# A change to a kernel

A Trainium2 kernel in Tile for eight cores. Each change is traced through the code before it is run; then its result is given, and at the end why.

## The inputs

From the reference program:

~~~python
D_MODEL = 1024
BATCH = 1
SEQ = 512
DEPTH = 2
CHUNK = 64
N_MIXERS = 4
Q_BLOCK = 128
EPS = 1e-6
SUBLN_EPS = 1e-5
NEG = -1e30
N_BUCKETS = 32
MAX_DISTANCE = 128
N_ATT_HEADS = 8
DA_HEADS = N_ATT_HEADS
DA_DIM = D_MODEL // (2 * DA_HEADS)
DA_VDIM = 2 * DA_DIM
CONV_WIDTH = 31
SA_HEADS = N_ATT_HEADS
SA_DIM = D_MODEL // SA_HEADS
SA_LATENT = 256
IDX_HEADS = 8
IDX_DIM = 64
TOPK_MAX = 256
SA_QBLOCK = 64
SA_IN = D_MODEL + SA_LATENT + IDX_HEADS * IDX_DIM + IDX_DIM + IDX_HEADS
SG_CHUNK = 128
SG_WIDTH = 2 * D_MODEL
SG_GROUPS = 8
FFN_DIM = 2816
FFN_CONV = 3
kernel_name = "hybrid_streaming_interleaved_trunk"
~~~

The reference program's inputs, by name, type and shape, before any split over the cores:

~~~text
x: bfloat16 [1, 512, 1024]
c: bfloat16 [1, 1024]
rel_table: bfloat16 [32, 8]
ada_w: bfloat16 [2, 1024, 6144]
ada_b: bfloat16 [2, 6144]
norm_g: bfloat16 [2, 2, 1024]
final_g: bfloat16 [1024]
da_w_in: bfloat16 [1, 1024, 3072]
da_lam: bfloat16 [1, 4, 64]
da_subln_g: bfloat16 [1, 128]
da_w_out: bfloat16 [1, 1024, 1024]
cv_w_pw1: bfloat16 [1, 1024, 2048]
cv_b_pw1: bfloat16 [1, 2048]
cv_w_dw: bfloat16 [1, 31, 1024]
cv_b_dw: bfloat16 [1, 1024]
cv_ln_g: bfloat16 [1, 1024]
cv_ln_b: bfloat16 [1, 1024]
cv_w_pw2: bfloat16 [1, 1024, 1024]
cv_b_pw2: bfloat16 [1, 1024]
sa_w_in: bfloat16 [0, 1024, 1864]
sa_kv_g: bfloat16 [0, 256]
sa_w_uk: bfloat16 [0, 256, 8, 128]
sa_w_uv: bfloat16 [0, 256, 8, 128]
sa_w_out: bfloat16 [0, 1024, 1024]
sg_w_in: bfloat16 [0, 1024, 4096]
sg_b_in: bfloat16 [0, 4096]
sg_ln_g: bfloat16 [0, 2048]
sg_ln_b: bfloat16 [0, 2048]
sg_w_s: bfloat16 [0, 8, 128, 128]
sg_b_s: bfloat16 [0, 8, 128]
sg_w_out: bfloat16 [0, 2048, 1024]
sg_b_out: bfloat16 [0, 1024]
ff_w_up: bfloat16 [2, 1024, 5632]
ff_w_dw: bfloat16 [2, 3, 5632]
ff_b_dw: bfloat16 [2, 5632]
ff_w_down: bfloat16 [2, 2816, 1024]
~~~

## The kernel

This version passes the check below. Parts that the changes do not touch are left out, as marked.

~~~python
import numpy as np
import concourse.bass as bass
from concourse import mybir
BF = mybir.dt.bfloat16
F32 = mybir.dt.float32
I32 = mybir.dt.int32
F16 = mybir.dt.float16
ACTF = mybir.ActivationFunctionType
OP = mybir.AluOpType
AX = mybir.AxisListType
GROUPS = [list(range(8))]
NEG = -1e30
LAM0 = 0.2
MW = (128, 128, 96)
def input_shard_spec():
    e = ("core_a", "core_b", "hbm")
    return {
        "rel_table": (None, e),
        "ff_w_down": (None, e, None),
        "cv_w_dw": (None, None, e),
        "cv_b_dw": (None, e),
    }
def _onehot():
    rel = np.arange(-511, 129)
    n = np.abs(rel)
    large = np.full_like(n, 8)
    for i, t in enumerate((12, 16, 23, 32, 46, 64, 91)):
        large = np.where(n >= t, 9 + i, large)
    b = np.where(n < 8, n, large) + np.where(rel > 0, 16, 0)
    oh = np.zeros((32, 640), np.float32)
    oh[b, np.arange(640)] = 1.0
    return oh
RS = 0.38420359
def kernel(tc, ins, outs):
# ... lines 35 to 39 left out
    fv_dram = nc.dram_tensor("fv_scratch", [1, 640], BF)
    eng = {mybir.EngineType.PE, mybir.EngineType.Activation, mybir.EngineType.DVE, mybir.EngineType.SP, mybir.EngineType.Pool}
    with tc.sbuf_pool(name="wp", bufs=1) as wp, tc.sbuf_pool(name="work", bufs=2) as sp, \
            tc.psum_pool(name="ps", bufs=5) as pp, tc.psum_pool(name="po", bufs=1) as pop, \
            tc.psum_pool(name="pb", bufs=2) as pbp, tc.manual_schedule(engines=eng):
        def load(dst, src):
            nc.sync.dma_start(out=dst, in_=src)
        def psum():
            return pp.tile([128, 512], F32, name="ps")
        def psumb(dt=BF):
            return pbp.tile([128, 1024], dt, name="pb")
        def bc(ap, n):
            return ap.unsqueeze(2).to_broadcast([ap.shape[0], ap.shape[1], n])
        def bck(ap):
            return ap.unsqueeze(1).to_broadcast([128, 8, ap.shape[1]])
        V_AB, V_NG, NV1 = 0, 12, 44
        abrow = wp.tile([12, 128], BF, name="abrow")
        ngrow = wp.tile([32, 128], BF, name="ngrow")
        crow = wp.tile([8, 128], BF, name="crow")
        load(crow[:], ins["c"][0].rearrange("(k p) -> k p", p=128))
        xt = wp.tile([128, 4, 1024], BF, name="xt")
        def load_x(i):
            load(xt[:, i], ins["x"][0, 128 * i:128 * i + 128])
        load_x(0)
        load_x(1)
        ada = [wp.tile([128, 8, 3, 256], BF, name=f"ada{l}") for l in range(2)]
        def load_ada(l, jj, k0):
            load(ada[l][:, k0:k0 + 4, jj, :],
                 ins["ada_w"][l, 128 * k0:128 * k0 + 512, bass.ds(pid * 256 + 2048 * jj, 256)]
                 .rearrange("(k p) c -> p k c", p=128))
# ... lines 70 to 74 left out
        tabc = wp.tile([32, 1], BF, name="tabc")
        oh = wp.tile([32, 640], BF, name="oh")
        win = wp.tile([128, 3, 8, 128], BF, name="win")
        def load_win(j, k0):
            load(win[:, j, k0:k0 + 4, :],
                 ins["da_w_in"][0, 128 * k0:128 * k0 + 512, bass.ds(pid * 128 + 1024 * j, 128)]
                 .rearrange("(k p) c -> p k c", p=128))
# ... lines 82 to 85 left out
        vrow2 = wp.tile([NV2, 128], BF, name="vrow2")
        sgrow = wp.tile([1, 128], BF, name="sgrow")
        lamr = wp.tile([128, 4, 64], BF, name="lamr")
        xo_row = wp.tile([64, 1024], BF, name="xo_row")
        drow = wp.tile([8, 2, 352], BF, name="drow")
        cwr = wp.tile([31, 128], BF, name="cwr")
        bm = wp.tile([128, 512], BF, name="bm")
        wout = wp.tile([128, 8, 1024], BF, name="wout")
        def load_bm():
            load(bm[:], bass.AP(fv_dram, 0, [[1, 128], [1, 512]]))
# ... lines 96 to 107 left out
            def one():
                if small:
                    load(*small.pop(0))
# ... lines 111 to 123 left out
        wup, wdn = [], []
        def ff_loads(l):
            up = wp.tile([128, 8, 2, 352], BF, name=f"wup{l}", tag=("wup0", "wout")[l])
            dn = wp.tile([128, 3, 1024], BF, name=f"wdn{l}", tag=("wdn0", "win")[l])
# ... lines 128 to 138 left out
        def pw2_loads():
            return [(pw2[0:1, r, 0:2], pw2[:, r], ins["cv_w_pw2"][0, 128 * r:128 * r + 128]) for r in range(8)]
        def batch(loads, n):
            nc.vector.memset(loads[0][0], 0.0)
            for _ in range(n):
                _, d, s_ = loads.pop(0)
                load(d, s_)
        pw1 = wp.tile([128, 8, 2, 128], BF, name="pw1")
        pw2 = wp.tile([128, 8, 1024], BF, name="pw2")
        def load_rest1():
            nc.vector.memset(ada[1][0:1, 0, 0, 0:2], 0.0)
            for jj in range(3):
                for k0 in (0, 4):
                    load_ada(1, jj, k0)
        def load_pw1():
            nc.vector.memset(pw1[0:1, 0, 0, 0:2], 0.0)
            for g in range(2):
                load(pw1[:, :, g], ins["cv_w_pw1"][0, :, bass.ds(pid * 128 + 1024 * g, 128)].rearrange("(k p) c -> p k c", p=128))
        warm = wp.tile([128, 256], BF, name="warm")
        nc.vector.memset(warm[:], 0.0)
        ident = wp.tile([128, 128], BF, name="ident")
        nc.gpsimd.memset(ident[:], 0.0)
        nc.gpsimd.affine_select(out=ident[:], in_=ident[:], compare_op=OP.not_equal, fill=1.0, base=0,
                                pattern=[[-1, 128]], channel_multiplier=1)
        identf = wp.tile([128, 128], F32, name="identf")
        nc.vector.tensor_copy(identf[:], ident[:])
        identh = wp.tile([128, 128], F16, name="identh")
        nc.vector.tensor_copy(identh[:], ident[:])
        nc.gpsimd.dma_start(out=tabc[:], in_=ins["rel_table"][:, :])
        nc.gpsimd.dma_start(out=oh[:], in_=oh_dram[:, :])
        nc.gpsimd.dma_start(out=ngrow[:], in_=ins["norm_g"][:, :, :].rearrange("l n (k p) -> (l n k) p", p=128))
        nc.gpsimd.dma_start(out=lamr[:], in_=ins["da_lam"][0].partition_broadcast(128))
        nc.gpsimd.dma_start(out=sgrow[:], in_=ins["da_subln_g"][:, :])
        anti = wp.tile([128, 128], BF, name="anti")
        nc.gpsimd.memset(anti[:], 0.0)
        nc.gpsimd.affine_select(out=anti[:], in_=anti[:], compare_op=OP.not_equal, fill=1.0, base=-127,
                                pattern=[[1, 128]], channel_multiplier=1)
        ones = wp.tile([128, 128], BF, name="ones")
# ... lines 177 to 179 left out
        epsr = wp.tile([128, 32], BF, name="epsr")
# ... lines 181 to 183 left out
        mhalf = wp.tile([128, 2], F32, name="mhalf")
        nc.vector.memset(mhalf[:], -0.5)
        def rpow(ms):
            r = sp.tile([128, 2], F32, name="rpow")
            nc.gpsimd.tensor_tensor(out=r[:], in0=ms, in1=mhalf[:], op=OP.pow)
            return r
        def warm_pe(n):
            if n == 0:
                return
            ps = psum()
            for _ in range(n):
                nc.tensor.matmul(ps[:, 0:256], warm[:, 0:128], warm[:], start=True, stop=True)
        warm_pe(7)
        pv = psumb()
        nc.tensor.transpose(pv[:, 0:8], crow[:], ident[:8, :8])
        cT = wp.tile([128, 8], F32, name="cT")
        nc.vector.tensor_copy(cT[:], pv[:, 0:8])
        cth = wp.tile([128, 8], F32, name="cth")
        nc.scalar.activation(cth[:], cT[:], ACTF.Tanh, scale=0.5)
        nc.vector.scalar_tensor_tensor(out=cth[:], in0=cth[:], scalar=1.0, in1=cT[:], op0=OP.add, op1=OP.mult)
        cact = wp.tile([128, 8], F16, name="cact")
        nc.vector.tensor_scalar(out=cact[:], in0=cth[:], scalar1=0.5, scalar2=None, op0=OP.mult)
        warm_pe(10)
        vT = wp.tile([128, NV1], F32, name="vT")
        def ab_cols():
            pv = psumb()
            nc.tensor.transpose(pv[:, 0:12], abrow[:], ident[:12, :12])
            nc.vector.tensor_copy(vT[:, 0:12], pv[:, 0:12])
        def ng_cols():
            pv = psumb()
            nc.tensor.transpose(pv[:, 0:32], ngrow[:], ident[:32, :32])
            nc.vector.tensor_scalar(out=vT[:, V_NG:NV1], in0=pv[:, 0:32], scalar1=RS, scalar2=None, op0=OP.mult)
        mods = {}
        def allgather(mine, every, pat, stream):
            with tc.collective(replica_groups=GROUPS, shared_outs=[every], sems=1, stream=stream) as cc:
                (r,) = cc.sems
                inc = cc.remote_dma_broadcast_einops(every, mine, remote_sem=r, repeat=pat)
                cc.wait_inc(r, inc, acquire=[every])
        cur = []
        def send_in(cc, sems, mine, every, **pat):
            incs = [cc.remote_dma_broadcast_einops(e, m, remote_sem=r, **pat) for r, m, e in zip(sems, mine, every)]
            for r, i, e in zip(sems, incs, every):
                cc.wait_inc(r, i, acquire=[e])
        class shared:
            def __init__(self, outs, n, stream):
                self.cm = tc.collective(replica_groups=GROUPS, shared_outs=outs, sems=n, stream=stream)
            def __enter__(self):
                cc = self.cm.__enter__()
                cur.append((cc, list(cc.sems)))
            def __exit__(self, *a):
                cur.pop()
                return self.cm.__exit__(*a)
        def allgather2(mine, every, pat, stream):
            n = len(mine)
            if cur:
                cc, sems = cur[-1]
                send_in(cc, [sems.pop(0) for _ in range(n)], mine, every, repeat=pat)
                return
            with tc.collective(replica_groups=GROUPS, shared_outs=every, sems=n, stream=stream) as cc:
                send_in(cc, cc.sems, mine, every, repeat=pat)
        def alltoall(mine, every, pat, stream):
            if cur:
                cc, sems = cur[-1]
                send_in(cc, [sems.pop(0)], [mine], [every], rearrange=pat)
                return
            with tc.collective(replica_groups=GROUPS, shared_outs=[every], sems=1, stream=stream) as cc:
                (r,) = cc.sems
                inc = cc.remote_dma_broadcast_einops(every, mine, remote_sem=r, rearrange=pat)
                cc.wait_inc(r, inc, acquire=[every])
        def ada_part(l, jjs, tag):
            n = len(jjs)
            ps = psum()
            for i, jj in enumerate(jjs):
                for a in range(2):
                    c0 = 2 * i + a
                    for k in range(8):
                        nc.tensor.matmul(ps[:, c0:c0 + 1], ada[l][:, k, jj, 128 * a:128 * a + 128], cact[:, k:k + 1],
                                         start=(k == 0), stop=(k == 7))
            return lambda: ada_send(l, jjs, tag, ps)
        def ada_send(l, jjs, tag, ps):
            n = len(jjs)
            mine = wp.tile([128, n, 2], F32, name=f"am{tag}")
            bias = vT[:, V_AB:V_AB + 12].rearrange("p (a x) -> p x a", a=2)[:, 3 * l + jjs[0]:3 * l + jjs[0] + n]
            nc.vector.tensor_tensor(out=mine[:], in0=ps[:, 0:2 * n].rearrange("p (j c) -> p j c", c=2), in1=bias, op=OP.add)
            ev = wp.tile([128, n, 16], F32, name=f"ae{tag}")
            allgather(mine[:], ev[:].rearrange("p j (r c) -> p j r c", c=2), "R p j c -> S p j R c", "ada")
            for i, jj in enumerate(jjs):
                mods[(l, 2 * jj)] = ev[:, i, 0:8]
                mods[(l, 2 * jj + 1)] = ev[:, i, 8:16]
        def gain(l, which):
            sc = mods[(l, 1 if which == 0 else 4)]
            a = wp.tile([128, 8], F32, name=f"gain{l}{which}")
            o = V_NG + (l * 2 + which) * 8
            nc.vector.scalar_tensor_tensor(out=a[:], in0=sc, scalar=1.0, in1=vT[:, o:o + 8], op0=OP.add, op1=OP.mult)
            return a[:]
        def rsq_steps(ms, n):
            y0 = sp.tile([128, n], F32, name=f"rs_y{n}")
            t = sp.tile([128, n], F32, name=f"rs_t{n}")
            v = sp.tile([128, n], F32, name=f"rs_v{n}")
            stt = nc.vector.scalar_tensor_tensor
            tt = nc.vector.tensor_tensor
            return v, [
                lambda: nc.vector.tensor_scalar(out=y0[:].bitcast(I32), in0=ms.bitcast(I32), scalar1=-0.5, scalar2=1597403007.0,
                                                op0=OP.mult, op1=OP.add),
                lambda: tt(out=t[:], in0=y0[:], in1=y0[:], op=OP.mult),
                lambda: tt(out=t[:], in0=t[:], in1=ms, op=OP.mult),
                lambda: stt(out=v[:], in0=t[:], scalar=-3.30390914, in1=t[:], op0=OP.add, op1=OP.mult),
                lambda: stt(out=v[:], in0=v[:], scalar=4.90667284, in1=y0[:], op0=OP.add, op1=OP.mult),
            ]
        def run(steps, fill=None):
            for st in steps:
                st()
                if fill:
                    fill.pop(0)()
            while fill:
                fill.pop(0)()
        def rsq(ms, n, fill=None):
            v, steps = rsq_steps(ms, n)
            run(steps[:1])
            run(steps[1:], fill)
            return v
        xo = [wp.tile([128, 8, 32], F32, name=f"xo{h}") for h in range(2)]
        def new_ht(nm):
            t = [wp.tile([128, 8, 258], F16, name=f"ht{nm}{h}", tag=f"ht{h}", bufs=2) for h in range(2)]
            nc.gpsimd.memset(t[0][:, :, 0:2], 0.0)
            return t
        xsq = {}
        def x_sq_a(h):
            ssq = wp.tile([128, 2], F32, name=f"xssq{h}")
            xsq[h] = ssq
            scr = sp.tile([128, 1024], BF, name="xscr", bufs=2)
            nc.scalar.activation(scr[:], xt[:, 2 * h], ACTF.Square, accum_out=ssq[:, 0:1])
            scr2 = sp.tile([128, 1024], BF, name="xscr", bufs=2)
            nc.vector.scalar_tensor_tensor(out=scr2[:], in0=xt[:, 2 * h + 1], scalar=1.0, in1=xt[:, 2 * h + 1],
                                           op0=OP.mult, op1=OP.mult, accum_out=ssq[:, 1:2])
        def x_sq_p():
            ssq = wp.tile([128, 2], F32, name="xssq1")
            xsq[1] = ssq
            scr = sp.tile([128, 1024], BF, name="xscr", bufs=2)
            nc.scalar.activation(scr[:], xt[:, 2], ACTF.Square, accum_out=ssq[:, 0:1])
        def x_sq_d():
            scr2 = sp.tile([128, 1024], BF, name="xscr", bufs=2)
            nc.vector.scalar_tensor_tensor(out=scr2[:], in0=xt[:, 3], scalar=1.0, in1=xt[:, 3],
                                           op0=OP.mult, op1=OP.mult, accum_out=xsq[1][:, 1:2])
        def x_sq_b(h, fill=()):
            ms = wp.tile([128, 2], F32, name=f"xms{h}")
            nc.vector.tensor_scalar(out=ms[:], in0=xsq[h][:], scalar1=1.0 / 1024, scalar2=1e-6, op0=OP.mult, op1=OP.add)
            r = rpow(ms[:])
            for f in fill:
                f()
            dgr = wp.tile([128, 2, 128], F16, name=f"dgr{h}")
            for i in range(2):
                nc.vector.tensor_scalar(out=dgr[:, i], in0=identh[:], scalar1=r[:, i:i + 1], scalar2=1.0 / RS,
                                        op0=OP.mult, op1=OP.mult)
            return dgr
        def x_tr(h, dgr):
            pss = []
            for kk in range(4):
                ps = psum()
                for k in range(2):
                    for i in range(2):
                        nc.tensor.matmul(ps[:, 256 * k + 128 * i:256 * k + 128 * i + 128],
                                         xt[:, 2 * h + i, 128 * (2 * kk + k):128 * (2 * kk + k) + 128], dgr[:, i],
                                         start=True, stop=True)
                pss.append(ps)
            return pss
        def x_ev(h, pss, ht, a1, s1, Ks=(0, 1, 2, 3, 4, 5, 6, 7)):
            for K in Ks:
                src = pss[K // 2][:, 256 * (K % 2):256 * (K % 2) + 256]
                dst = ht[h][:, K, 2:258]
                if K // 2 % 2 == 0:
                    nc.vector.tensor_scalar(out=dst, in0=src, scalar1=a1[:, K:K + 1], scalar2=s1[:, K:K + 1], op0=OP.mult, op1=OP.add)
                else:
                    nc.scalar.activation(dst, src, ACTF.Identity, bias=s1[:, K:K + 1], scale=a1[:, K:K + 1])
        qT = wp.tile([128, 512], F16, name="qT")
        kT = wp.tile([128, 512], F16, name="kT")
        vv = wp.tile([128, 4, 128], BF, name="vv")
        def qkv(h, ht, parts="qkv"):
            ht, o = ht[h], 2
            if "q" in parts:
                pq = psum()
                for k in range(8):
                    nc.tensor.matmul(pq[:, 0:256], win[:, 0, k], ht[:, k, o:o + 256], start=(k == 0), stop=(k == 7))
                nc.vector.tensor_scalar(out=qT[:, 256 * h:256 * h + 256], in0=pq[:, 0:256], scalar1=0.125, scalar2=None, op0=OP.mult)
            if "k" in parts:
                pk = psum()
                for k in range(8):
                    nc.tensor.matmul(pk[:, 0:256], win[:, 1, k], ht[:, k, o:o + 256], start=(k == 0), stop=(k == 7))
                nc.scalar.copy(kT[:, 256 * h:256 * h + 256], pk[:, 0:256])
            if "v" in parts:
                pvv = psum()
                for i in range(2):
                    for k in range(8):
# ... lines 377 to 379 left out
        oT = [wp.tile([128, 256], BF, name=f"oT{h}") for h in range(2)]
        oR = [wp.tile([128, 8, 32], BF, name=f"oR{h}") for h in range(2)]
        att = {}
        opsum = {}
        def lg(i):
            w = 128 * (i + 1)
            ps = [psum()[:, 0:w], psum()[:, 0:w]]
            for m in range(2):
                nc.tensor.matmul(ps[m], anti[:], bm[:, 384 - 128 * i:512], start=True, stop=False)
                nc.tensor.matmul(ps[m], qT[64 * m:64 * m + 64, 128 * i:128 * i + 128], kT[64 * m:64 * m + 64, 0:w],
                                 start=False, stop=True)
            sm = sp.tile([128, 2], F32, name="sm")
            nm = sp.tile([128, 2], F32, name="nm")
            es = []
            for m in range(2):
                nc.vector.tensor_reduce(out=nm[:, m:m + 1], in_=ps[m], axis=AX.X, op=OP.max, negate=True)
                e = sp.tile([128, 512], F16, name=f"e{m}")
                nc.scalar.activation(e[:, 0:w], ps[m], ACTF.Exp, bias=nm[:, m:m + 1], accum_out=sm[:, m:m + 1])
                es.append(e)
            att[i] = (es, sm)
        def sm2_parts(i):
# ... lines 401 to 403 left out
            def a():
                rs = sp.tile([128, 2], F32, name="rs")
                st["rs"] = rs
                nc.vector.reciprocal(rs[:], sm[:])
            def b():
                rs = st["rs"]
                nc.vector.tensor_tensor(out=rs[:, 1:2], in0=rs[:, 1:2], in1=nlam[:], op=OP.mult)
                p1 = sp.tile([128, 512], F16, name="p1")
                st["p1"] = p1
                nc.vector.tensor_scalar(out=p1[:, 0:w], in0=es[0][:, 0:w], scalar1=rs[:, 0:1], scalar2=None, op0=OP.mult)
            def c():
                p = sp.tile([128, 512], F16, name="p")
                nc.vector.scalar_tensor_tensor(out=p[:, 0:w], in0=es[1][:, 0:w], scalar=st["rs"][:, 1:2], in1=st["p1"][:, 0:w],
                                               op0=OP.mult, op1=OP.add)
                att[i] = p
            return [a, b, c]
        def sm2(i):
            for f in sm2_parts(i):
                f()
        def tp(i, wn=0):
            h, ii = i // 2, i % 2
            w = 128 * (i + 1)
            p = att[i]
            if ii == 0:
                opsum[h] = (pop.tile([128, 512], F32, name="po"), sp.tile([128, 2], F32, name="ossq"))
            ops, ossq = opsum[h]
            pb = psumb(F16)
            for kb in range(i + 1):
                nc.tensor.transpose(pb[:, 128 * kb:128 * kb + 128], p[:, 128 * kb:128 * kb + 128], identh[:])
            pT = sp.tile([128, 512], F16, name="pT")
            nc.scalar.copy(pT[:, 0:w], pb[:, 0:w])
            warm_pe(wn)
            for kb in range(i + 1):
                nc.tensor.matmul(ops[:, 128 * ii:128 * ii + 128], pT[:, 128 * kb:128 * kb + 128], vv[:, kb],
                                 start=(kb == 0), stop=(kb == i))
            scr = sp.tile([128, 128], BF, name="oscr")
            nc.scalar.activation(scr[:], ops[:, 128 * ii:128 * ii + 128], ACTF.Square, accum_out=ossq[:, ii:ii + 1])
        def subln(h, fill=None):
            ops, ossq = opsum[h]
            ms = sp.tile([128, 2], F32, name="oms")
            nc.vector.tensor_scalar(out=ms[:], in0=ossq[:], scalar1=1.0 / 128, scalar2=1e-5, op0=OP.mult, op1=OP.add)
            r = rpow(ms[:])
            for f in fill or ():
                f()
            on = sp.tile([128, 2, 128], F16, name="on")
            for ii in range(2):
                nc.vector.tensor_scalar(out=on[:, ii], in0=ops[:, 128 * ii:128 * ii + 128], scalar1=r[:, ii:ii + 1],
                                        scalar2=1.0 / RS, op0=OP.mult, op1=OP.mult)
            att["on"] = on
        def o_send(h):
            on = att["on"]
            pb = psumb(F16)
            for ii in range(2):
                nc.tensor.transpose(pb[:, 128 * ii:128 * ii + 128], on[:, ii], identh[:])
            nc.vector.tensor_scalar(out=oT[h][:], in0=pb[:, 0:256], scalar1=sg8[:, 0:1], scalar2=None, op0=OP.mult)
            alltoall(oT[h][:].rearrange("p (s j) -> p s j", s=8), oR[h][:], "R p S j -> S p R j", f"s{h}")
        def proj_tok(w, rhs, g, h):
            proj_ev(proj_mm(w, rhs), g, h)
        def proj_mm(w, rhs):
            ps = psum()
            for m in range(8):
                for r in range(8):
                    nc.tensor.matmul(ps[:, 32 * m:32 * m + 32], w[:, r, 128 * m:128 * m + 128], rhs[:, r],
                                     start=(r == 0), stop=(r == 7))
            return ps
        def proj_ev(ps, g, h):
            t = sp.tile([128, 8, 32], F32, name="rt")
            nc.vector.tensor_tensor(out=t[:], in0=ps[:, 0:256].rearrange("p (m j) -> p m j", m=8), in1=bc(g, 32), op=OP.mult)
            nc.vector.tensor_tensor(out=xo[h][:], in0=xo[h][:], in1=t[:], op=OP.add)
        nst = {}
        def norm_a(h, a):
            xa = sp.tile([128, 8, 32], F32, name="xa")
            nc.gpsimd.tensor_tensor(out=xa[:], in0=xo[h][:], in1=bc(a, 32), op=OP.mult)
            sq = sp.tile([128, 8, 32], BF, name="sq")
            nc.scalar.activation(sq[:], xo[h][:], ACTF.Square)
            nst[h] = (xa, sq)
        def norm_steps(h, s, dt=F16):
            xa, sq = nst[h]
            ps = psum()
            nc.tensor.matmul(ps[:, 0:32], ones[:], epsr[:], start=True, stop=False)
            for k in range(8):
                nc.tensor.matmul(ps[:, 0:32], ones[:], sq[:, k], start=False, stop=(k == 7))
            r, steps = rsq_steps(ps[:, 0:32], 32)
            dst = sp.tile([128, 8, 32], dt, name="hm")
            if s is None:
                steps.append(lambda: nc.vector.tensor_tensor(out=dst[:], in0=xa[:], in1=bck(r[:]), op=OP.mult))
            else:
                steps.append(lambda: nc.vector.tensor_tensor(out=xa[:], in0=xa[:], in1=bck(r[:]), op=OP.mult))
                steps.append(lambda: nc.vector.tensor_tensor(out=dst[:], in0=xa[:], in1=bc(s, 32), op=OP.add))
            return dst, steps
        def norm_b(h, s, name, dt=F16, fill=None):
            dst, steps = norm_steps(h, s, dt)
            run(steps[:1])
            run(steps[1:], fill)
            return dst
        def gather(h, s, ht, name, fill=None):
            run(gather_steps(h, s, ht, name), fill)
        def ht_halves(ht, h):
            return [ht[h][:, k:k + 4, 2:258].rearrange("p k (r j) -> p k r j", r=8) for k in (0, 4)]
        def gather_steps(h, s, ht, name):
            hm, steps = norm_steps(h, None if name == "B" else s)
            def send():
                if h == 1 and name != "B":
                    nc.gpsimd.tensor_copy(ht[1][:, :, 0:2], ht[0][:, :, 256:258])
                allgather2([hm[:, k:k + 4] for k in (0, 4)], ht_halves(ht, h),
                           "R p k j -> S p k R j", f"s{h}")
            return steps + [send]
        dT = wp.tile([128, 6, 8], F32, name="dT")
        cvs = {}
        def up(h, l, ht, q, defer=False, late=False):
            m, g = q // 2, q % 2
            mw = MW[m]
            if q == 0:
                cvs[("hid", h)] = wp.tile([128, 3, 256], BF, name=f"hid{h}")
            ps = psum()
            for k in range(8):
                nc.tensor.matmul(ps[:mw, 0:258], wup[l][:, k, g, 128 * m:128 * m + mw], ht[h][:, k, :],
                                 start=(k == 0), stop=(k == 7))
            t = sp.tile([128, 256], F32, name=f"cvt{g}")
            def fa():
                nc.scalar.activation(t[:mw], ps[:mw, 2:258], ACTF.Identity, bias=dT[:mw, q, 6 + l:7 + l],
                                     scale=dT[:mw, q, 3 * l + 2:3 * l + 3])
            if not late:
                fa()
            def f1():
                nc.vector.scalar_tensor_tensor(out=t[:mw], in0=ps[:mw, 1:257], scalar=dT[:mw, q, 3 * l + 1:3 * l + 2],
                                               in1=t[:mw], op0=OP.mult, op1=OP.add)
            def f2():
                o = sp.tile([128, 256], BF, name=f"cvo{g}")
                nc.vector.scalar_tensor_tensor(out=o[:mw], in0=ps[:mw, 0:256], scalar=dT[:mw, q, 3 * l:3 * l + 1],
                                               in1=t[:mw], op0=OP.mult, op1=OP.add)
                cvs[(h, q)] = o
            if late:
                return [fa, f1, f2]
            if defer:
                return [f1, f2]
            f1()
            f2()
        def silu(h, m):
            mw = MW[m]
            sg = sp.tile([128, 256], BF, name="sg")
            nc.scalar.activation(sg[:mw], cvs[(h, 2 * m)][:mw], ACTF.Silu)
            cvs[("sg", h, m)] = sg
        def hmul(h, m, pool=False):
            mw = MW[m]
            (nc.gpsimd if pool else nc.vector).tensor_tensor(out=cvs[("hid", h)][:mw, m], in0=cvs[("sg", h, m)][:mw], in1=cvs[(h, 2 * m + 1)][:mw], op=OP.mult)
        def down(h, l, g, part):
            hid = cvs[("hid", h)]
            if part == 0:
                cvs[("dn", h)] = ([psum() for _ in range(4)] if h and l else
                                  [pbp.tile([128, 512], F32, name="pb"), pbp.tile([128, 512], F32, name="pb"),
                                   pop.tile([128, 512], F32, name="po"), psum()])
                for m in range(8):
                    for kt in range(2):
                        nc.tensor.matmul(cvs[("dn", h)][m // 2][:, 256 * (m % 2):256 * (m % 2) + 256],
                                         wdn[l][:MW[kt], kt, 128 * m:128 * m + 128], hid[:MW[kt], kt],
                                         start=(kt == 0 and m % 2 == 0), stop=False)
                return
            pds = [wp.tile([128, 4, 256], BF, name=f"pd{h}{i}") for i in range(2)]
# ... lines 563 to 569 left out
        def new_rv(l, h):
            rvs = [wp.tile([128, 8, 128], BF, name=f"rv{l}{h}{i}", tag=f"rv{h}{i}") for i in range(2)]
            cvs[("rv", h)] = rvs
            return [r[:] for r in rvs]
        def down_ev(cc, sems, h, l, g, pds, rvs):
            hid = cvs[("hid", h)]
            for m in range(8):
                ps = cvs[("dn", h)][m // 2][:, 256 * (m % 2):256 * (m % 2) + 256]
                if m % 2 == 0:
                    for b in range(2):
                        nc.tensor.matmul(cvs[("dn", h)][m // 2][:, 256 * b:256 * b + 256],
                                         wdn[l][:MW[2], 2, 128 * (m + b):128 * (m + b) + 128],
                                         hid[:MW[2], 2], start=False, stop=(b == 1))
                dst = pds[m // 4][:, m % 4, :]
                if m // 2 % 2 == 0:
                    nc.vector.tensor_scalar(out=dst, in0=ps, scalar1=g[:, m:m + 1], scalar2=None, op0=OP.mult)
                else:
                    nc.scalar.activation(dst, ps, ACTF.Copy, scale=g[:, m:m + 1])
                if m % 4 == 3:
                    i = m // 4
                    send_in(cc, [sems.pop(0)], [pds[i][:].rearrange("p m (s j) -> p m s j", s=8)],
                            [rvs[i][:].rearrange("p r (m j) -> p r m j", m=4)], rearrange="R p m S j -> S p R m j")
        def sum_rv(h, a):
            rvs = cvs[("rv", h)]
            ps = psum()
            for i in range(2):
                for r in range(8):
                    nc.tensor.matmul(ps[:, 128 * i:128 * i + 128], ident[:], rvs[i][:, r], start=(r == 0), stop=(r == 7))
            nc.vector.tensor_tensor(out=xo[h][:], in0=ps[:, 0:256].rearrange("p (m j) -> p m j", m=8), in1=xo[h][:], op=OP.add)
            if a is not None:
                norm_a(h, a)
        def ups(h, l, ht, ms, flush=True):
            for m in ms:
                up(h, l, ht, 2 * m)
                if ("pend", h) in cvs:
                    hmul(h, cvs.pop(("pend", h)))
                up(h, l, ht, 2 * m + 1)
                silu(h, m)
                cvs[("pend", h)] = m
            if flush:
                hmul(h, cvs.pop(("pend", h)))
        gb = wp.tile([128, 542], BF, name="gb")
        cR = [wp.tile([128, 8, 32], BF, name=f"cR{h}") for h in range(2)]
        def conf_up(h, ht, mid=None):
            ht, o = ht[h], 2
            pa, pg = psum(), psum()
            for k in range(8):
                nc.tensor.matmul(pg[:, 0:256], pw1[:, k, 1], ht[:, k, o:o + 256], start=(k == 0), stop=(k == 7))
            if mid:
                mid[0]()
            t = sp.tile([128, 256], F32, name="glt", tag="cvt0")
            nc.scalar.activation(t[:], pg[:, 0:256], ACTF.Tanh, bias=cbias[:, 1:2], scale=0.5)
            for k in range(8):
                if k == 4 and mid:
                    mid[1]()
                nc.tensor.matmul(pa[:, 0:256], pw1[:, k, 0], ht[:, k, o:o + 256], start=(k == 0), stop=(k == 7))
            return [
                lambda: nc.vector.tensor_scalar(out=t[:], in0=t[:], scalar1=1.0, scalar2=None, op0=OP.add),
                lambda: nc.vector.scalar_tensor_tensor(out=gb[:, 30 + 256 * h:286 + 256 * h], in0=pa[:, 0:256],
                                                       scalar=cbias[:, 0:1], in1=t[:], op0=OP.add, op1=OP.mult),
            ]
        def conv(h, t0, t1, defer=False):
            if t0 == 0:
                cvs[("pc", h)] = pop.tile([128, 512], F32, name="po")
            pc = cvs[("pc", h)]
            for tap in range(t0, t1):
                nc.tensor.matmul(pc[:, 0:256], dg[:, tap], gb[:, 256 * h + tap:256 * h + tap + 256], start=(tap == 0), stop=(tap == 30))
            if t1 < 31:
                return
            cb = wp.tile([128, 256], BF, name=f"cb{h}")
            def tail():
                nc.vector.tensor_scalar(out=cb[:], in0=pc[:, 0:256], scalar1=vT2[:, V_BD:V_BD + 1], scalar2=None, op0=OP.add)
                conv_send(h, cb)
            if defer:
                return tail
            tail()
        def conv_send(h, cb):
            alltoall(cb[:].rearrange("p (s j) -> p s j", s=8), cR[h][:], "R p S j -> S p R j", f"s{h}")
        def add_pbg(h):
            nc.vector.tensor_tensor(out=xo[h][:], in0=xo[h][:], in1=bc(pbg[:], 32), op=OP.add)
        def ln_mm(h):
            sq = sp.tile([128, 8, 32], BF, name="sq")
            ps, ps2 = psum(), psum()
            xc = sp.tile([128, 8, 32], F32, name="xc")
            m2 = sp.tile([128, 32], F32, name="mu")
            xg = sp.tile([128, 8, 32], F32, name="xa")
            va = sp.tile([128, 32], F32, name="va")
            cvs[("ln", h)] = (xg, va)
            def mean():
                nc.scalar.activation(sq[:], cR[h][:], ACTF.Square)
                for k in range(8):
                    nc.tensor.matmul(ps[:, 0:32], ones[:], cR[h][:, k], start=(k == 0), stop=(k == 7))
                nc.scalar.activation(m2[:], ps[:, 0:32], ACTF.Square)
                nc.vector.tensor_tensor(out=xc[:], in0=cR[h][:], in1=bck(ps[:, 0:32]), op=OP.subtract)
                nc.gpsimd.tensor_tensor(out=xg[:], in0=xc[:], in1=bc(vT2[:, V_LG:V_LG + 8], 32), op=OP.mult)
            def var():
                for k in range(8):
                    nc.tensor.matmul(ps2[:, 0:32], ones[:], sq[:, k], start=(k == 0), stop=(k == 7))
            return mean, var, ps2, m2
        def ln_va(h, ps2, m2):
            va = cvs[("ln", h)][1]
            nc.vector.scalar_tensor_tensor(out=va[:], in0=ps2[:, 0:32], scalar=1e-6, in1=m2[:], op0=OP.add, op1=OP.subtract)
            nc.vector.tensor_scalar(out=va[:], in0=va[:], scalar1=1e-6, scalar2=None, op0=OP.max)
        def ln(h, fill=None):
            xg, va = cvs[("ln", h)]
            r, steps = rsq_steps(va[:], 32)
            steps.append(lambda: nc.vector.tensor_tensor(out=xg[:], in0=xg[:], in1=bck(r[:]), op=OP.mult))
            run(steps, fill)
            nc.vector.tensor_tensor(out=xg[:], in0=xg[:], in1=bc(vT2[:, V_LB:V_LB + 8], 32), op=OP.add)
            si = sp.tile([128, 8, 32], BF, name="si")
            nc.scalar.activation(si[:], xg[:], ACTF.Silu)
            cvs[("si", h)] = si
        def finish_steps(h):
            hf, steps = norm_steps(h, None, BF)
            cvs[("hf", h)] = hf
            return steps
        def finish_b(h):
            hf = cvs[("hf", h)]
            pb = psumb()
            for k in range(8):
                nc.tensor.transpose(pb[:32, 128 * k:128 * k + 128], hf[:, k], ident[:])
            fos = [wp.tile([32, 512], BF, name=f"fo{h}{i}") for i in range(2)]
            nc.vector.tensor_copy(fos[0][:], pb[:32, 0:512])
            nc.scalar.copy(fos[1][:], pb[:32, 512:1024])
            finish_c(h, fos)
        def new_fr(h, n):
            w = 1024 // n
            cvs[("fr", h)] = [wp.tile([32, 8, w], BF, name=f"fr{h}{i}", tag=(("pw2", "pw1"), ("ada0", "ada1", "oh", "bm"))[h][i])
                              for i in range(n)]
            return cvs[("fr", h)]
        def finish_c(h, fos):
            n = len(fos)
            w = 1024 // n
            frs = cvs.get(("fr", h)) or new_fr(h, n)
            allgather2([f[:] for f in fos], [f[:] for f in frs], "R p f -> S p R f", f"s{h}")
            for i in range(n):
                q = (nc.sync, nc.scalar)[i % 2 if h else 0]
                q.dma_start(out=out[0, 256 * h:256 * h + 256, w * i:w * i + w].rearrange("(r j) c -> j r c", r=8),
                            in_=frs[i][:])
        def finish_last():
            rvs = cvs[("rv", 1)]
            sq = [sp.tile([128, 4, 32], BF, name=f"fsq{i}") for i in range(2)]
            xg = [sp.tile([128, 4, 32], F32, name=f"fxg{i}") for i in range(2)]
            pt = []
            sums = []
            for i in range(2):
                ps = psum()
                for r in range(8):
                    nc.tensor.matmul(ps[:, 0:128], ident[:], rvs[i][:, r], start=(r == 0), stop=(r == 7))
                sums.append(ps)
                x = xo[1][:, 4 * i:4 * i + 4]
                nc.vector.tensor_tensor(out=x, in0=ps[:, 0:128].rearrange("p (m j) -> p m j", m=4), in1=x, op=OP.add)
                nc.vector.tensor_tensor(out=xg[i][:], in0=x, in1=bc(fg[:, 4 * i:4 * i + 4], 32), op=OP.mult)
                nc.scalar.activation(sq[i][:], x, ACTF.Square)
            po = pop.tile([128, 512], F32, name="po")
            for q in range(2):
                pt.append(psum())
                for k in (2 * q, 2 * q + 1):
                    nc.tensor.transpose(pt[q][:32, 128 * (k % 2):128 * (k % 2) + 128], xg[0][:, k], identf[:])
            for k in range(8):
                nc.tensor.matmul(po[:32, 0:1], sq[k // 4][:, k % 4], ones[:, 0:1], start=(k == 0), stop=(k == 7))
            for q in range(2, 4):
                pt.append(psum())
                for k in (2 * q, 2 * q + 1):
                    nc.tensor.transpose(pt[q][:32, 128 * (k % 2):128 * (k % 2) + 128], xg[1][:, k - 4], identf[:])
            ms = sp.tile([32, 1], F32, name="fms")
            nc.vector.tensor_scalar(out=ms[:], in0=po[:32, 0:1], scalar1=1e-6, scalar2=None, op0=OP.add)
            r = sp.tile([32, 1], F32, name="fr_r")
            nc.gpsimd.tensor_tensor(out=r[:], in0=ms[:], in1=mhalf[:32, 0:1], op=OP.pow)
            rr = sp.tile([32, 1], F32, name="fr_s")
            nc.vector.tensor_scalar(out=rr[:], in0=r[:], scalar1=1.0 / RS, scalar2=None, op0=OP.mult)
            fos = [wp.tile([32, 256], BF, name=f"fo1{i}") for i in range(4)]
            for q in range(4):
                if q % 2 == 0:
                    nc.vector.tensor_scalar(out=fos[q][:], in0=pt[q][:32, 0:256], scalar1=rr[:, 0:1], scalar2=None, op0=OP.mult)
                else:
                    nc.scalar.activation(fos[q][:], pt[q][:32, 0:256], ACTF.Copy, scale=rr[:, 0:1])
            finish_c(1, fos)
        ht0 = new_ht("0")
        fps, fps2 = psum(), pop.tile([128, 512], F32, name="po")
        nc.tensor.matmul(fps[0:1, 0:320], tabc[:], oh[:, 0:320], start=True, stop=True)
        nc.tensor.matmul(fps2[0:1, 0:320], tabc[:], oh[:, 320:640], start=True, stop=True)
        warm_pe(6)
        x_sq_a(0)
        fvr = wp.tile([1, 640], BF, name="fvr")
# ... lines 755 to 758 left out
        dgr0 = x_sq_b(0, [ab_cols, send, ng_cols])
        warm_pe(5)
        pss = x_tr(0, dgr0)
        nc.vector.memset(win[0:1, 1, 4, 0:2], 0.0)
# ... lines 763 to 768 left out
        load_rest0()
        warm_pe(5)
        lp = wp.tile([128, 2, 64], F32, name="lp")
        nc.vector.tensor_tensor(out=lp[:], in0=lamr[:, 0:4:2, :], in1=lamr[:, 1:4:2, :], op=OP.mult)
        ls = wp.tile([128, 2], F32, name="ls")
        nc.vector.tensor_reduce(out=ls[:], in_=lp[:], axis=AX.X, op=OP.add)
        le = wp.tile([128, 2], F32, name="le")
        nc.scalar.activation(le[:], ls[:], ACTF.Exp)
        a1 = gain(0, 0)
        s1 = mods[(0, 0)]
        x_ev(0, pss, ht0, a1, s1)
        qkv(0, ht0, "qk")
        nlam = wp.tile([128, 1], F32, name="nlam")
        nc.vector.scalar_tensor_tensor(out=nlam[:], in0=le[:, 1:2], scalar=-LAM0, in1=le[:, 0:1], op0=OP.add, op1=OP.subtract)
        psg = psumb()
        nc.tensor.transpose(psg[:, 0:1], sgrow[:], ident[:1, :1])
        sg8 = wp.tile([128, 1], F32, name="sg8")
# ... lines 786 to 794 left out
        dgr1 = x_sq_b(1, sm2_parts(1))
        warm_pe(6)
        pss = x_tr(1, dgr1)
        x_ev(1, pss, ht0, a1, s1, (0, 1, 2, 3))
        tp(1)
        x_ev(1, pss, ht0, a1, s1, (4, 5, 6, 7))
        subln(0)
        pb = psumb()
        for k in range(8):
            nc.tensor.transpose(pb[:, 64 * k:64 * k + 64], xo_row[:, 128 * k:128 * k + 128], ident[:64, :64])
        for h in range(2):
            nc.scalar.copy(xo[h][:], pb[:, 0:512].rearrange("p (k a j) -> p a k j", k=8, a=2)[:, h])
        qkv(1, ht0, "qkv")
        o_send(0)
        l_ff0 = ff_loads(0)
        batch(l_ff0, 8)
        lg(2)
        send = ada_part(0, [1, 2], "01")
        send()
        lg(3)
        g1 = mods[(0, 2)]
        a2 = gain(0, 1)
        pp0 = proj_mm(wout, oR[0])
        pv2 = psumb()
        nc.tensor.transpose(pv2[:, 0:NV2], vrow2[:], ident[:NV2, :NV2])
        nc.tensor.transpose(pv2[:, 64:95], cwr[:], ident[:31, :31])
        for m in range(3):
            for g in range(2):
                o = 128 + 8 * (2 * m + g)
                nc.tensor.transpose(pv2[:MW[m], o:o + 8], drow[:, g, 128 * m:128 * m + MW[m]], ident[:8, :8])
        sm2(2)
        proj_ev(pp0, g1, 0)
        norm_a(0, a2)
        tp(2, 5)
        sm2(3)
        htA = new_ht("A")
        steps = gather_steps(0, mods[(0, 3)], htA, "A")
        cw = wp.tile([128, 31], BF, name="cw")
        nc.scalar.activation(cw[:], pv2[:, 64:95], ACTF.Copy, scale=0.5)
        dg = wp.tile([128, 31, 128], BF, name="dg", tag="xt")
        def dg_build(t0, t1):
            nc.gpsimd.tensor_tensor(out=dg[:, t0:t1], in0=ident[:].unsqueeze(1).to_broadcast([128, t1 - t0, 128]),
                                    in1=bc(cw[:, t0:t1], 128), op=OP.mult)
        run(steps)
        tp(3, 4)
        tsil = sp.tile([128, 2], F32, name="tsil")
        nc.scalar.activation(tsil[:], warm[:, 0:2], ACTF.Silu)
        vT2 = wp.tile([128, NV2], F32, name="vT2")
        nc.scalar.activation(vT2[:, 0:16], pv2[:, 0:16], ACTF.Copy, scale=RS)
        nc.scalar.copy(vT2[:, 16:NV2], pv2[:, 16:NV2])
        nc.scalar.copy(dT[:, 0:4], pv2[:, 128:160].rearrange("p (a b) -> p a b", b=8))
        nc.scalar.copy(dT[:96, 4:6], pv2[:96, 160:176].rearrange("p (a b) -> p a b", b=8))
        subln(1)
        warm_pe(9)
        o_send(1)
        f = up(0, 0, htA, 0, defer=True)
        for t0 in range(0, 16, 4):
            dg_build(t0, t0 + 4)
        batch(l_ff0, 3)
        load_rest1()
        f[0]()
        f[1]()
        proj_tok(wout, oR[1], g1, 1)
        norm_a(1, a2)
        f = up(0, 0, htA, 1, defer=True)
        f[0]()
        f[1]()
        silu(0, 0)
        f = up(0, 0, htA, 2, defer=True)
        steps = gather_steps(1, mods[(0, 3)], htA, "A")
        f3 = up(0, 0, htA, 3, defer=True)
        run(steps, [lambda: hmul(0, 0, True)] + f + f3)
        load_pw1()
        silu(0, 1)
        up(0, 0, htA, 4)
        hmul(0, 1, True)
        up(0, 0, htA, 5)
        silu(0, 2)
        hmul(0, 2)
        send = ada_part(1, [0, 1, 2], "1")
        send()
        g2a = mods[(0, 5)]
        nc.vector.memset(gb[:, 0:30], 0.0)
        new_rv(0, 0)
        down(0, 0, g2a, 0)
        down(0, 0, g2a, 1)
        for t0 in range(16, 31, 4):
            dg_build(t0, min(31, t0 + 4))
        ups(1, 0, htA, [0], flush=False)
        l_pw2, l_ff1 = pw2_loads(), ff_loads(1)
        batch(l_pw2, 6)
        b1 = gain(1, 0)
        b2 = gain(1, 1)
        g1b = mods[(1, 2)]
        pbg = wp.tile([128, 8], F32, name="pbg")
        nc.vector.tensor_tensor(out=pbg[:], in0=g1b, in1=vT2[:, V_PB2:V_PB2 + 8], op=OP.mult)
        htB = new_ht("B")
        s1h = wp.tile([128, 8], F16, name="s1h")
        nc.vector.tensor_copy(s1h[:], mods[(1, 0)])
        cbias = wp.tile([128, 2], F32, name="cbias")
        def conf_bias():
            ps = psum()
            for g in range(2):
                for k in range(8):
                    nc.tensor.matmul(ps[:, g:g + 1], pw1[:, k, g], s1h[:, k:k + 1], start=(k == 0), stop=(k == 7))
            nc.vector.tensor_tensor(out=cbias[:], in0=ps[:, 0:2], in1=vT2[:, V_B1:V_B1 + 2], op=OP.add)
            nc.vector.tensor_scalar(out=cbias[:, 1:2], in0=cbias[:, 1:2], scalar1=0.5, scalar2=None, op0=OP.mult)
        def ffn_tail(l, ht, a, g, mk, after2):
# ... lines 903 to 908 left out
            f4 = up(1, l, ht, 4, defer=True)
            steps = mk()
            f3[0]()
            f3[1]()
            f5 = up(1, l, ht, 5, defer=True)
            def f4b():
                f4[1]()
                silu(1, 2)
            def f5b():
                f5[1]()
                hmul(1, 2)
            run(steps, [f4[0], f4b, lambda: hmul(1, 1), f5[0], f5b])
            down(1, l, g, 0)
            down(1, l, g, 1)
            after2()
        with shared(ht_halves(htB, 0) + new_rv(0, 1), 4, "s1"):
            ffn_tail(0, htA, b1, g2a, lambda: gather_steps(0, mods[(1, 0)], htB, "B"), lambda: add_pbg(0))
        conf_bias()
        run(conf_up(0, htB))
        batch(l_pw2, 2)
        batch(l_ff1, 3)
        with shared(ht_halves(htB, 1) + [cR[0][:]], 3, "s1"):
            sum_rv(1, b1)
            conv(0, 0, 6)
            gather(1, mods[(1, 0)], htB, "B")
            add_pbg(1)
            conv(0, 6, 31)
        warm_pe(2)
        *mv, ps2, m2 = ln_mm(0)
        f = conf_up(1, htB, mid=mv)
        f[0]()
        ln_va(0, ps2, m2)
        ln(0, f[1:])
        batch(l_ff1, 5)
        conv(1, 0, 8)
        pp0 = proj_mm(pw2, cvs[("si", 0)])
        proj_ev(pp0, g1b, 0)
        norm_a(0, b2)
        conv(1, 8, 20)
        htC = new_ht("C")
        with shared(ht_halves(htC, 0) + [cR[1][:]], 3, "s0"):
            steps = gather_steps(0, mods[(1, 3)], htC, "C")
            ct = conv(1, 20, 31, defer=True)
            run(steps, [lambda: None] * 4 + [ct])
        batch(l_ff1, 3)
        warm_pe(8)
        mean, var, ps2, m2 = ln_mm(1)
        mean()
        var()
        ln_va(1, ps2, m2)
        ln(1)
        warm_pe(4)
        f0 = up(0, 1, htC, 0, defer=True)
        f1 = up(0, 1, htC, 1, defer=True)
        pp1 = proj_mm(pw2, cvs[("si", 1)])
        f0[0]()
        f0[1]()
        f2 = up(0, 1, htC, 2, late=True)
        proj_ev(pp1, g1b, 1)
        silu(0, 0)
        norm_a(1, b2)
        f2.pop(0)()
        steps = gather_steps(1, mods[(1, 3)], htC, "C")
        run(steps, [f1[0], f1[1], lambda: hmul(0, 0, True)])
        f2[0]()
        f2[1]()
        up(0, 1, htC, 3)
        silu(0, 1)
        cvs[("pend", 0)] = 1
        up(0, 1, htC, 4)
        hmul(0, cvs.pop(("pend", 0)), True)
        up(0, 1, htC, 5)
        silu(0, 2)
        fB = up(1, 1, htC, 0, defer=True)
        hmul(0, 2)
        fg = vT2[:, V_FG:V_FG + 8]
        g2b = mods[(1, 5)]
        new_rv(1, 0)
        down(0, 1, g2b, 0)
        fB[0]()
        fB[1]()
        down(0, 1, g2b, 1)
        up(1, 1, htC, 1)
        silu(1, 0)
        cvs[("pend", 1)] = 0
        with shared(new_rv(1, 1) + [f[:] for f in new_fr(0, 2) + new_fr(1, 4)], 8, "s1"):
            ffn_tail(1, htC, fg, g2b, lambda: finish_steps(0), lambda: finish_b(0))
            warm_pe(10)
            finish_last()
~~~

## The check

Each version is built for the chip and then run in the instruction-level simulator with its race detector on. The run must end, and the outputs must be finite and agree with the reference within bounds. A version can fail by a data race, a semaphore race, a deadlock, NaN or inf, wrong values, a read of memory that it has not written, or a refusal by the build. The simulator fills memory that was never written with NaN and refuses most reads of bytes that still belong to an earlier tile. Tile gives a tile its slot at its first write; tiles of one tag take their slots in the order in which the code first writes them, while other ready work may be reordered; a deadlock over slots is found when the kernel is built.

## Change 1, to the kernel above

~~~diff
--- before.py
+++ after.py
@@ -303,9 +303,12 @@
             run(steps[1:], fill)
             return v
         xo = [wp.tile([128, 8, 32], F32, name=f"xo{h}") for h in range(2)]
-        def new_ht(nm):
+        def new_ht(nm, s=None):
             t = [wp.tile([128, 8, 258], F16, name=f"ht{nm}{h}", tag=f"ht{h}", bufs=2) for h in range(2)]
-            nc.gpsimd.memset(t[0][:, :, 0:2], 0.0)
+            if s is None:
+                nc.gpsimd.memset(t[0][:, :, 0:2], 0.0)
+            else:
+                nc.gpsimd.tensor_scalar(out=t[0][:, :, 0:2], in0=bc(s, 2), scalar1=-1.0, scalar2=None, op0=OP.mult)
             return t
         xsq = {}
         def x_sq_a(h):
@@ -501,7 +504,7 @@
         def ht_halves(ht, h):
             return [ht[h][:, k:k + 4, 2:258].rearrange("p k (r j) -> p k r j", r=8) for k in (0, 4)]
         def gather_steps(h, s, ht, name):
-            hm, steps = norm_steps(h, None if name == "B" else s)
+            hm, steps = norm_steps(h, None)
             def send():
                 if h == 1 and name != "B":
                     nc.gpsimd.tensor_copy(ht[1][:, :, 0:2], ht[0][:, :, 256:258])
@@ -509,7 +512,25 @@
                            "R p k j -> S p k R j", f"s{h}")
             return steps + [send]
         dT = wp.tile([128, 6, 8], F32, name="dT")
+        fb = wp.tile([128, 2, 6], F32, name="fb")
         cvs = {}
+        def ffn_bias(l, s):
+            sh = sp.tile([128, 8], F16, name="sh")
+            nc.vector.tensor_copy(sh[:], s)
+            cs = sp.tile([128, 6], F32, name="cs")
+            nc.vector.tensor_tensor(out=cs[:], in0=dT[:, :, 3 * l], in1=dT[:, :, 3 * l + 1], op=OP.add)
+            nc.vector.tensor_tensor(out=cs[:], in0=cs[:], in1=dT[:, :, 3 * l + 2], op=OP.add)
+            ps = psum()
+            for q in range(6):
+                m, g = q // 2, q % 2
+                for k in range(8):
+                    nc.tensor.matmul(ps[:MW[m], q:q + 1], wup[l][:, k, g, 128 * m:128 * m + MW[m]], sh[:, k:k + 1],
+                                     start=(k == 0), stop=(k == 7))
+            def ev():
+                for p, a, b in ((128, 0, 4), (MW[2], 4, 6)):
+                    nc.vector.tensor_tensor(out=cs[:p, a:b], in0=ps[:p, a:b], in1=cs[:p, a:b], op=OP.mult)
+                    nc.vector.tensor_tensor(out=fb[:p, l, a:b], in0=cs[:p, a:b], in1=dT[:p, a:b, 6 + l], op=OP.add)
+            return ev
         def up(h, l, ht, q, defer=False, late=False):
             m, g = q // 2, q % 2
             mw = MW[m]
@@ -521,7 +542,7 @@
                                  start=(k == 0), stop=(k == 7))
             t = sp.tile([128, 256], F32, name=f"cvt{g}")
             def fa():
-                nc.scalar.activation(t[:mw], ps[:mw, 2:258], ACTF.Identity, bias=dT[:mw, q, 6 + l:7 + l],
+                nc.scalar.activation(t[:mw], ps[:mw, 2:258], ACTF.Identity, bias=fb[:mw, l, q:q + 1],
                                      scale=dT[:mw, q, 3 * l + 2:3 * l + 3])
             if not late:
                 fa()
@@ -827,7 +848,7 @@
         norm_a(0, a2)
         tp(2, 5)
         sm2(3)
-        htA = new_ht("A")
+        htA = new_ht("A", mods[(0, 3)])
         steps = gather_steps(0, mods[(0, 3)], htA, "A")
         cw = wp.tile([128, 31], BF, name="cw")
         nc.scalar.activation(cw[:], pv2[:, 64:95], ACTF.Copy, scale=0.5)
@@ -845,8 +866,9 @@
         nc.scalar.copy(dT[:, 0:4], pv2[:, 128:160].rearrange("p (a b) -> p a b", b=8))
         nc.scalar.copy(dT[:96, 4:6], pv2[:96, 160:176].rearrange("p (a b) -> p a b", b=8))
         subln(1)
-        warm_pe(9)
+        fbe = ffn_bias(0, mods[(0, 3)])
         o_send(1)
+        fbe()
         f = up(0, 0, htA, 0, defer=True)
         for t0 in range(0, 16, 4):
             dg_build(t0, t0 + 4)
@@ -945,13 +967,13 @@
         proj_ev(pp0, g1b, 0)
         norm_a(0, b2)
         conv(1, 8, 20)
-        htC = new_ht("C")
+        htC = new_ht("C", mods[(1, 3)])
         with shared(ht_halves(htC, 0) + [cR[1][:]], 3, "s0"):
             steps = gather_steps(0, mods[(1, 3)], htC, "C")
             ct = conv(1, 20, 31, defer=True)
             run(steps, [lambda: None] * 4 + [ct])
         batch(l_ff1, 3)
-        warm_pe(8)
+        ffn_bias(1, mods[(1, 3)])()
         mean, var, ps2, m2 = ln_mm(1)
         mean()
         var()
~~~

### Trace

1. The hunks in order.
 - `new_ht(nm, s=None)`: with `s`, a GpSimd `tensor_scalar` writes `-s` into the two halo columns `t[0][:, :, 0:2]` (tag `ht0`, two slots) in place of a zero memset.
 - `gather_steps`: `norm_steps(h, None)` is now always used, so the step that adds `s` goes.
 - New tile `fb` [128,2,6] F32 in `wp`; new `ffn_bias` with `sh` and `cs` in `sp`, one `psum()` bank, and reads of `dT` and `wup[l]`.
 - `up`: the bias operand moves from `dT[:mw, q, 6 + l:7 + l]` to `fb[:mw, l, q:q + 1]`.
 - `htA` and `htC` pass `mods[(0, 3)]` and `mods[(1, 3)]`.
 - `warm_pe(9)` becomes `ffn_bias(0, ...)`, with `fbe()` after `o_send(1)`; `warm_pe(8)` becomes `ffn_bias(1, ...)()`.

2. Algebra. Before, the hidden state held `xa*r + s`, with zeros in the halo. Now it holds `xa*r`, and each token owes `s`. For hidden channel c, the convolution of a constant `s` gives `(W^T s)_c * (d0 + d1 + d2)`. `cs` holds the tap sum, `ps` holds `W^T s`, and `fb = cs*ps + dT[..., 6 + l]`. At the left edge, the shifted value must be 0, so the raw value must be `-s`, which is what the new halo writes. For h = 1 the copy `ht[1][:, :, 0:2] <- ht[0][:, :, 256:258]` carries raw values, consistent with the rest. The rewrite is sound as mathematics.

3. Halo operand. `bc(s, 2)` views the [128,8] F32 slice as [128,8,2] with a zero step; the output is [128,8,2] F16 in SBUF. GpSimd may not touch PSUM, as the Trainium skill says on PSUM, but `mods` entries are slices of the SBUF tile `ev`. `send()` for `ada_part(0, [1, 2], "01")` precedes `new_ht("A", ...)` and makes key (0,3); `ada_part(1, [0, 1, 2], "1")` makes (1,3) before `htC`. Tag `ht0` allocates 0, A, B, C over two slots, so C follows A; the new write stands where the memset stood. Nothing is lost there.

4. Step counts in `run`. `norm_steps(h, None)` yields 5 + 1 steps, and `send` makes 7 instead of 8. At C, h = 0, the fill is four empty lambdas and `ct`: `ct` runs after step 5, still before `send`, so `sems.pop(0)` is taken in the same order, one for `conv_send` and two for `allgather2`. At A, h = 1, there are five fills and seven steps; at C, h = 1, three fills. The while loop empties any rest. Every wait stays with its send.

5. PSUM in `ffn_bias`. Each q is a complete group of eight matmuls into column q: q = 0 has start at k = 0 and stop at k = 7, q = 3 likewise, q = 5 writes 96 partitions. The Trainium skill on PSUM says `first_mm` clears bits, not data, so the next group's start leaves closed columns intact. No two groups are open at once. Only columns 0..3 over 128 partitions, and 4..5 over `MW[2]` = 96, are read in `ev`, so no unwritten PSUM is read. One bank of five is held across `o_send(1)`, which takes from `pb` instead. The F16 `sh` against BF `wup` is the same pairing as BF `win` and F16 `ht`, and both are two-byte operands.

6. Are the weights there? For l = 0, `batch(l_ff0, 8)` precedes `ffn_bias(0)`, and three loads follow. The body of `ff_loads` is partly left out; `up(0, 0, htA, 0)` also precedes the last three and needs all eight k for g = 0. Which loads the first eight contain for g = 1 is not visible. For l = 1 the batches are 3 + 5 + 3 = 11 and all precede `ffn_bias(1)`.

7. Who writes `dT` before `ffn_bias` reads it? The printed writers are `nc.scalar.copy(dT[:, 0:4], ...)`, all 128 partitions for q 0..3, and `nc.scalar.copy(dT[:96, 4:6], ...)`, partitions 0..95 only for q 4 and 5. The new lines read `in0=dT[:, :, 3 * l], in1=dT[:, :, 3 * l + 1]`: 128 partitions by six q. For l = 0 the elements at partitions 96..127, q = 4 and 5, taps 0 and 1, have no printed writer, and the next line adds tap 2 there.
 Does something else fill them? `dT = wp.tile([128, 6, 8], F32, name="dT")` is followed by `fb` and `cvs` with no memset, and the tile has its own tag. The source columns `pv2[..., 160:176]` are transposed for `MW[2]` = 96 rows only, which is why the copy stops at 96. The omitted stretches before this point cannot be confirmed; no printed line suggests a fill there.

8. Did the earlier code read that corner? `up` reads `dT[:mw, q, ...]` with `mw` = 96 for q = 4 and 5, in `fa`, `f1` and `f2`. So the corner was never touched before; the change opens it.

9. Does the later restriction close it? `ev` uses `cs[:p, a:b]` with p = 96 for columns 4..5, and `up` reads `fb[:96, l, 4:6]`. The bad values therefore never reach an output. But the first `tensor_tensor` already reads 32 partitions by two columns per operand that nobody has written; the memory there is NaN. The read itself is the fault, on every schedule.

10. `fb` by itself: columns 0..3 over 128 rows and 4..5 over 96 rows are written by `fbe()` before `up(0, 0, htA, 0)`; for l = 1, before `up(0, 1, htC, 0)`. No gap.

11. Weighing. The algebra, banks, semaphores and step order hold. The certain fault on the printed lines is the unwritten corner of `dT`, met at the first `tensor_tensor` of `ffn_bias(0)`. It could also be reported as a NaN on the way, but the read comes first. The forecast is a read of never-written memory.

Verdict before the run: it reads memory that it has not written, or goes out of bounds (chance of passing: 12 in 100).

### Result

The version read memory that it had not written, or went out of bounds.

~~~text
concourse.bass_interp.WorkerFailure: Worker process crashed during simulation: 1 (exit code 1), 2 (exit code 1), 3 (exit code 1), 6 (exit code 1), 7 (exit code 1), 8 (exit code 1)
Worker 1 raised RuntimeError: Attempt to read data for sbuf tensor dT_209 (id: 46) accessed memory that's partially uninitialized
(The other workers' errors are in this exception's `raised`, and on stderr.)
~~~

## Trying a fix

Step 7 found this fault. The message's `dT_209` is the tile `dT`, and "partially uninitialized" is its corner at partitions 96..127, q 4 and 5, which the tap sum in `ffn_bias` reads over all 128 partitions. The repair must sum taps only where `dT` is written.

~~~diff
--- before.py
+++ after.py
@@ -519,6 +519,7 @@
             nc.vector.tensor_copy(sh[:], s)
             cs = sp.tile([128, 6], F32, name="cs")
-            nc.vector.tensor_tensor(out=cs[:], in0=dT[:, :, 3 * l], in1=dT[:, :, 3 * l + 1], op=OP.add)
-            nc.vector.tensor_tensor(out=cs[:], in0=cs[:], in1=dT[:, :, 3 * l + 2], op=OP.add)
+            for p, a, b in ((128, 0, 4), (MW[2], 4, 6)):
+                nc.vector.tensor_tensor(out=cs[:p, a:b], in0=dT[:p, a:b, 3 * l], in1=dT[:p, a:b, 3 * l + 1], op=OP.add)
+                nc.vector.tensor_tensor(out=cs[:p, a:b], in0=cs[:p, a:b], in1=dT[:p, a:b, 3 * l + 2], op=OP.add)
             ps = psum()
             for q in range(6):
~~~

The tap sums now cover 128 partitions for q 0..3 and 96 for q 4 and 5, exactly what the two copies into `dT` write and what `ev` reads. No tile is added, so space is unchanged. The remaining risk is a fault the crash hid: the numerical effect of holding the unshifted state in F16, the halo's GpSimd instruction with a zero-step input, or ordering around the longer life of the bank. The algebra holds, so a pass is likely. Chance of passing: 85 in 100.

The patched version passed the check.

The run confirms that the narrowed tap sums pass the check; the patched version was not run on a chip. The patch cures the fault: the unwritten corner is no longer read. It costs two more VectorE additions per call of `ffn_bias` and gives up no part of the change. The try's "must sum taps only where `dT` is written" is too strong: it is enough that every element read has been written, so a fill of `dT` ahead of the two copies would also meet the rule.

## Why change 1 failed

The rule, from the check, is that a VectorE read of memory never written is refused, even if its result is dropped later. Before the change, `up` stayed clear of the corner through its slice `dT[:mw, q, ...]`. By the code, stale bytes there would stay in their own partitions and reach no output on a chip; only the checker objects (not run).

The trace in hindsight. Step 7 decided it: it set the two copies into `dT` against the full read, and step 8 showed that `up` stops short of the corner. Steps 9 and 11 followed that to the read that the simulator refuses.

Step 7's doubt, that lines left out might fill the corner, is settled by the message. Step 6 rested on the left-out part of `ff_loads`; the patched version leaves those lines alone and passed, so the simulator had no objection there. No second fault showed.

To carry over. When a change reads a whole tile that earlier code read only in slices, compare the new extent with every write to that tile, above all where the last block has fewer partitions.
